# A change to a kernel

A Trainium2 kernel in raw Bass. Each change is traced through the code before it is run; then its result is given, and at the end why.

## The inputs

From the reference program:

~~~python
D_MODEL = 2048
BATCH = 1
SEQ = 512
DEPTH = 1
CTX_LEN = 256
GRID_W = 64
S5_WIDTH = 1024
S5_GROUP = 16
S5_GROUPS = S5_WIDTH // S5_GROUP
S5_STATE = 64
HY_WIDTH = 1024
HY_BANDS = 16
HY_POS_DIM = 1 + 2 * HY_BANDS
HY_HIDDEN = 64
HY_DECAY_TARGET = 1e-2
HY_FAST_PCT = 0.3
HY_SLOW_PCT = 1.5
SHORT_CONV = 3
D_FF = -(-8 * D_MODEL // (3 * 256)) * 256
IN_COLS = S5_WIDTH + 3 * HY_WIDTH + 2 * D_MODEL
N_ADA = 6
EPS = 1e-6
DT_MIN = 1e-3
DT_MAX = 1e-1
kernel_name = "hybrid_s5_hyena_prefix_dit_block"
~~~

The reference program's inputs, by name, type and shape:

~~~text
x: float32 [1, 512, 2048]
c: float32 [1, 2048]
ctx: float32 [1, 256, 2048]
c_ctx: float32 [2048]
w_ada: float32 [1, 2048, 12288]
b_ada: float32 [1, 12288]
norm_mix: float32 [1, 2048]
w_in: float32 [1, 2048, 8192]
s5_a_re: float32 [1, 2, 64, 64]
s5_a_im: float32 [1, 2, 64, 64]
s5_log_dt: float32 [1, 2, 64]
s5_b_re: float32 [1, 2, 64, 64, 16]
s5_b_im: float32 [1, 2, 64, 64, 16]
s5_c_re: float32 [1, 2, 64, 16, 64]
s5_c_im: float32 [1, 2, 64, 16, 64]
s5_d: float32 [1, 1024]
w_glu: float32 [1, 1024, 4096]
hy_conv_w: float32 [1, 3, 3072]
hy_conv_b: float32 [1, 3072]
hy_f1_w: float32 [1, 33, 64]
hy_f1_b: float32 [1, 64]
hy_f1_freq: float32 [1, 64]
hy_f2_w: float32 [1, 64, 64]
hy_f2_b: float32 [1, 64]
hy_f2_freq: float32 [1, 64]
hy_f3_w: float32 [1, 64, 2048]
hy_decay: float32 [1, 2, 1024]
hy_bias: float32 [1, 1024]
w_hy_out: float32 [1, 1024, 2048]
w_out: float32 [1, 2048, 2048]
norm_ffn: float32 [1, 2048]
w_ffn_in: float32 [1, 2048, 11264]
w_ffn_out: float32 [1, 5632, 2048]
norm_f: float32 [2048]
~~~

## The kernel

This version passes the check below. Parts that the changes do not touch are left out, as marked.

~~~python
import math
import numpy as np
import concourse.bass as bass
from concourse import mybir
P = 128
D = 2048
SEQ = 512
CTX = 256
GRID = 64
S5W = 1024
HYW = 1024
STATE = 64
# ... lines 13 to 18 left out
KT = D // P
# ... lines 20 to 41 left out
U_K = 4
# ... lines 43 to 81 left out
def block_kernel(nc, vecs_d, w_ac_d, w_ar_d, w_in_d, w_glu_d, w_hy_d, w_out_d, w_fi_d, w_fo_d, x_d, ctx_d,
# ... lines 83 to 109 left out
    ada = [at(f"ada_mix{j}", (24, 174, 190)[j], [P, KT, 2, P]) for j in range(3)]
# ... lines 111 to 118 left out
    c_raw = at("c_raw", 142, [P, KT, CTX])
# ... lines 120 to 202 left out
    s_vec, s_par, s_filt, s_dec, s_f3w, s_ctx = (sem(n) for n in
# ... lines 204 to 217 left out
    s_h1p, s_h1a, s_h1 = sem("filter_psum"), sem("filter_arg"), sem("filter_sin")
# ... lines 219 to 251 left out
    m_sg, m_free, m_sum, m_hi, m_lo = (sem(n) for n in
        ("glu_sigmoid", "merge_free", "merged_ready", "merged_hi_ready", "merged_lo_ready"))
    o_free = sem("out_free")
    s_acc = sem("acc_ready")
    s_hm, s_dg, s_rsb = sem("h2_scaled"), sem("rstd_diagonal"), sem("rstd_broadcast")
    fa_free, ft_rd, fh_rd, fl_rd = (sem(n) for n in
        ("ffn_a_free", "ffn_prod_ready", "ffn_hi_ready", "ffn_lo_ready"))
    fd_free = sem("ffn_out_free")
    o_rd, s_out = sem("out_ready"), sem("out_stored")
    gates_v = gates_d.rearrange("(g m) p t -> g m p t", g=2)
    u_v = u_d.rearrange("(g h) j c -> g h j c", h=GROUP)
    y_v = y_d.rearrange("(g h) j c -> g h j c", h=GROUP)
    def w_slice(n):
        if n < H_MRG:
            return w_in_d[n // 2][:, HU * (n % 2):HU * (n % 2) + HU]
        if n < H_OUT:
            m, r = PARTS[n - H_MRG]
            return w_hy_d[m] if r == 2 else w_glu_d[m][:, HU * r:HU * r + HU]
        m, r = (n - H_OUT) // 2, n % 2
        return w_out_d[m][:, HU * r:HU * r + HU]
    def ffn_slice(f):
        q, r = f // F_Q, f % F_Q
        if r < F_IN:
            return w_fi_d[F_IN * q + r]
        m, h = (r - F_IN) // 2, (r - F_IN) % 2
        return w_fo_d[KT * q + m][:, F_CUT * h:(F_CUT, UNIT2)[h]]
    def width(n):
        r = (n - N_HU) % F_Q - F_IN
        return HU if n < N_HU or r < 0 else (F_CUT, UNIT2 - F_CUT)[r % 2]
    def slot(n):
        return n % 3 if n < N_HU else (3, 1, 2, 0)[(n - N_HU) % 4]
    def row_slot(r):
        return r % 4 if r < N_WIDE else r % 2
    def row_loads(r):
        s = row_slot(r)
        return sum(row_slot(i) == s for i in range(r + 1)) + (NS // 2 if s >= 2 else 0)
    loads = [sum(slot(i) == slot(n) for i in range(n + 1)) for n in range(N_FFN)]
    with nc.Block() as block:
        @block.sync
        def _(sp):
            def x_in(g):
                sp.dma_start(x_raw[:, 4 * g:4 * g + 4, :], x_d[:, 4 * g:4 * g + 4, :]).then_inc(s_x[g], 16)
            def ada_mix(c):
                if c >= 3:
                    sp.wait_ge(am_used, c - 2)
                sp.dma_start(ada[c % 3][:, :, :, :].rearrange("p j s m -> p (j s m)"), w_ac_d[c]).then_inc(am_in[c % 3], 16)
            def tab_in(c):
                sp.dma_start(tab_f[c][:, :, :], tabk_d[c].rearrange("p (t k) -> p t k", t=4)).then_inc(s_tabf[c], 16)
            def weights(n):
                if n >= 3:
                    sp.wait_ge(w_used, n - 2)
# ... lines 303 to 327 stand in the diff
                weights(n)
            def gates_in(i):
                if i >= 2:
                    sp.wait_ge(m_sum, i - 1)
                sp.dma_start(gT[i % 2][:, :, :], gates_v[:, ORDER[i]].rearrange("g p t -> p g t")).then_inc(gt_in[i % 2], 16)
            for j in range(2 * N_FILL):
                weights(H_MRG + j)
            for b in range(2):
                sp.wait_ge(g_st[b], 16 * KT)
            sp.wait_ge(pq_ps, 8)
            for i in range(2):
                gates_in(i)
            n = H_MRG + 2 * N_FILL
            for i in range(KT):
                for r in range(3 if ORDER[i] >= N_FILL else 1):
                    weights(n)
                    n += 1
                if i >= 2:
                    gates_in(i)
            def ffn_weights(f):
                n = N_HU + f
                if f == 0:
                    sp.wait_ge(m_sum, KT)
                else:
                    sp.wait_ge(w_used, n - 3)
                sp.dma_start(hw_raw[slot(n)][:, 0:width(n)], ffn_slice(f)).then_inc(w_ld[slot(n)], 16)
            for n in range(H_OUT, N_HU):
                weights(n)
                if n == N_HU - 2:
                    sp.wait_ge(ada1_used, N_WIDE)
                    ffn_weights(0)
            for f in range(1, 4 * F_Q):
                ffn_weights(f)
            for g in range(8):
                sp.wait_ge(o_rd, 2 * (g + 1))
                sp.dma_start(out_d[2 * g:2 * g + 2].rearrange("k p t -> p k t"),
                             xacc[:, 2 * g:2 * g + 2, :]).then_inc(s_out, 16)
            sp.wait_ge(s_out, 128)
        @block.gpsimd
# ... lines 367 to 373 stand in the diff
                pool.dma_start(kf_d[f::2, cs, :, 512 * half:512 * half + 512].rearrange("g p c -> p g c"),
                               kfs[st % 2][:, :, :]).then_inc(kf_out[st % 2], 16)
            for j in range(2):
                pool.wait_ge(kf_out[j], 64)
            pool.wait_ge(am_used, KT)
            pool.dma_start(s5a[:, :, :], s5a_d).then_inc(s_par, 16)
            def b_slot(t):
                if t >= 2:
                    pool.wait_ge(bl_rd[1], t - 1)
                pool.dma_start(b_st[t % 2][:, :, :, :, :].rearrange("p k d g h -> p (k d g h)"), s5b_d[t]).then_inc(b_in[t % 2], 16)
            def c_slot(t):
                if t >= 2:
                    pool.wait_ge(cl_rd[1], t - 1)
                    pool.wait_ge(ld_rd, t - 1)
                pool.dma_start(c_st[t % 2][:, :, :].rearrange("p k h -> p (k h)"), s5c_d[t]).then_inc(c_in[t % 2], 16)
            b_slot(0)
            b_slot(1)
            def ada_in(r):
                if r >= 4:
                    pool.wait_ge(ada1_used, r - (3 if r < N_WIDE + 2 else 1))
                pool.dma_start(ada1m[row_slot(r)][:, :], w_ar_d[r]).then_inc(ada1_in[row_slot(r)], 16)
            for half in range(2):
                for b in range(2):
                    pool.wait_ge(u_out[b], 32 * (half + 1))
                if half:
                    pool.wait_ge(s_pow, 1)
                for j in range(CH):
                    r = GROUP * (CH - 1 - j)
                    pool.dma_start(U8[r:r + GROUP, 32 * half:32 * half + 32, :],
                                   u_v[32 * half:32 * half + 32, :, j, :].rearrange("g h c -> h g c")
                                   ).then_inc(u8_in[half], 16)
            for v in range(25):
                if v % 3 == 2:
                    pool.wait_ge(uh_rd, v // 3 + 1)
                    pool.dma_start(uh_d[v // 3], st_a[:, :]).then_inc(uh_out, 16)
                if v and v % 3 == 0:
                    pool.wait_ge(x0_rd, v // 3)
                    pool.dma_start(x0_d[v // 3 - 1], st_c[:, :]).then_inc(x0_out, 16)
                if v + 2 < NS:
                    b_slot(v + 2)
            pool.wait_ge(bl_rd[1], NS)
            c_slot(0)
            c_slot(1)
            pool.wait_ge(uh_out, 16 * ST)
            def toeplitz(t):
                pool.wait_ge(ld_rd, t + 1)
                pool.dma_start(l_d[t], Lst[t % 2][:, :]).then_inc(l_out, 16)
                if t + 2 < NS:
                    c_slot(t + 2)
                pool.wait_ge(l_out, 16 * (t + 1))
                if t >= 2:
# ... lines 425 to 463 left out
            for s in range(2):
                pool.dma_start(tg_raw[:, s, :, :, :].rearrange("p f e t -> p (f e t)"), tabs_d[2 + s]).then_inc(tg_in[s], 16)
            for n in range(2, 8):
                filter_spectrum(n)
            pool.wait_ge(pq_ps, 8)
            for r in range(62):
                if 2 <= r < 4:
                    pool.wait_ge(yv, 5 + r)
                ada_in(r)
            pool.wait_ge(w_used, H_OUT)
            pool.dma_start(postab2[:, :, :], postab_d).then_inc(s_pos, 16)
            for g in range(4):
                pool.dma_start(xacc[:, 4 * g:4 * g + 4, :], x_d[:, 4 * g:4 * g + 4, :]).then_inc(xa_in[g], 16)
                for r in range((62, 68, 80, 92)[g], (68, 80, 92, N_WIDE)[g]):
                    ada_in(r)
            for r in range(N_WIDE, 128):
                ada_in(r)
        @block.scalar
        def _(act):
            def split_hi(n):
                act.wait_ge(w_ld[slot(n)], 16 * loads[n])
                act.activation(hw_hi[slot(n)][:, 0:width(n)], hw_raw[slot(n)][:, 0:width(n)], ACT.Copy).then_inc(w_hi, 1)
            act.wait_ge(s_vec, 16)
            act.activation(silu_c[:, :, 0], vecs[:, V_C:V_C + KT], ACT.Silu)
            act.activation(silu_c[:, :, 1], vecs[:, V_CC:V_CC + KT], ACT.Silu).then_inc(s_silu, 1)
            def filter_sin(layer):
                act.wait_ge(s_h1a, layer + 1)
                for r in range(layer + 1):
                    ins = act.activation(fh[2 + layer][HID * r:HID * r + HID, :], fh[0][:, :], ACT.Sin)
                ins.then_inc(s_h1, 1)
            def square(k):
                if k >= 4:
                    act.wait_ge(s_squ, k - 3)
                if k >= KT:
                    act.wait_ge(s_xp, k - KT + 1)
                    act.activation(sqr[k % 4][:, :], x_raw[:, k - KT, :], ACT.Square).then_inc(s_sq, 1)
                else:
                    if k == 0:
                        act.wait_ge(s_ctx, 16)
                    act.activation(sqr[k % 4][:, 0:CTX], c_raw[:, k, :], ACT.Square).then_inc(s_sq, 1)
            def windows(t):
                if t >= 2:
                    act.wait_ge(s_tap, t - 1)
                for c in range(4):
                    act.activation(win[t % 2][c][:, :], decay[:, 512 * c:512 * c + 512], ACT.Exp,
                                   scale=vecs[:, V_NEGT + t:V_NEGT + t + 1]).then_inc(s_win, 1)
            def ada_rows(c):
                act.wait_ge(am_used, c + 1)
                act.activation(arow[c % 2][:, :], ps[6 + c % 2][:, 0:2 * P], ACT.Copy).then_inc(am_row, 1)
            def h_hi_tile(k):
                act.wait_ge(s_hv, k + 1)
                act.activation(h_hi[:, k, :], x_raw[:, k, :], ACT.Identity, bias=md[:, k, 0:1]).then_inc(s_hh, 1)
# ... lines 516 to 570 stand in the diff
                return ps[u if u < U_K else (6, 0, 1, 2)[u - U_K]]
            def c_bank(u):
                return ps[4 + u // 2][:, CTX * (u % 2):CTX * (u % 2) + CTX] if u < U_K else ps[(7, 4, 5, 3)[u - U_K]][:, 0:CTX]
            def store_u(u):
                b = u % 2
                act.wait_ge(w_used, max(2 * u + 2, 2 * U_K))
                if u >= 2:
                    act.wait_ge(u_out[b], 16 * (u // 2))
                act.activation(u_st[b][:, :, NC_CTX:], x_bank(u)[:, :].rearrange("p (c j) -> p j c", j=CH), ACT.Copy)
                act.activation(u_st[b][:, :, 0:NC_CTX], c_bank(u).rearrange("p (c j) -> p j c", j=CH),
                               ACT.Copy).then_inc(u_fa, 1)
                act.wait_ge(u_fa, u + 1)
                act.dma_start(u_d[P * u:P * u + P], u_st[b][:, :, :]).then_inc(u_out[b], 16)
            act.wait_ge(s_par, 16)
# ... lines 585 to 592 stand in the diff
                    act.wait_ge(lam_z, 2)
                    act.activation(lt[:, 7, :], lt[:, 5, :], ACT.Sin)
                    act.activation(lt[:, 8, :], lt[:, 6, :], ACT.Sin).then_inc(lam_s, 1)
                split_hi(2 * u + 3)
            def chunk_inputs(t):
                act.wait_ge(xs_ps, 2 * t + 2)
                for a in range(2):
                    for ri in range(2):
                        for d in range(2):
                            src = ps[2 + d][64 * ri:64 * ri + 64, 0:4 * NCH].rearrange("p (q a c) -> p a c q", a=2, c=NCH)[:, a]
                            dst = X[64 * a:64 * a + 64, :, ri, NPAIR * d + 2 * t:NPAIR * d + 2 * t + 2]
                            if d == 0:
                                act.activation(dst, src, ACT.Copy)
                            else:
                                act.activation(dst[:, 0:NC_CTX, :], src[:, NC_CTX - 1::-1, :], ACT.Copy)
                                ins = act.activation(dst[:, NC_CTX:NCH, :], src[:, NCH - 1:NC_CTX - 1:-1, :], ACT.Copy)
                ins.then_inc(xs_ev, 1)
            def input_matrices(t):
                for d in range(2):
                    act.wait_ge(bl_tr, 2 * t + d + 1)
                    act.activation(MT[d][:, :, :].rearrange("p a b -> p (a b)"), ps[4 + d][:, :], ACT.Copy).then_inc(mt_rd, 1)
            for v in range(24):
                u = U_H + v
                if v == 0:
                    store_u(U_H - 1)
                if 2 <= v < 18:
                    chunk_inputs(v - 2)
                split_hi(2 * u + 2)
                if 1 <= v < 17:
                    input_matrices(v - 1)
                split_hi(2 * u + 3)
            def gate_tile(g):
                b = g % 2
                act.wait_ge(w_used, 2 * (U_G + g) + 2)
                if g >= 2:
                    act.wait_ge(g_st[b], 16 * (g // 2))
                act.activation(gst[b][:, :], ps[b][:, :], ACT.Sigmoid).then_inc(g_free, 1)
                act.wait_ge(g_free, g + 1)
                act.dma_start(gates_d[g], gst[b][:, :]).then_inc(g_st[b], 16)
            def out_states(t):
                if t == 0:
                    act.wait_ge(rec_dn, 1)
                if t >= 2:
                    act.wait_ge(y_ps, t - 1)
                for d in range(2):
                    for a in range(2):
                        for ri in range(2):
                            src = X[64 * a:64 * a + 64, NC_CTX - 1:NCH - 1, ri, NPAIR * d + 2 * t:NPAIR * d + 2 * t + 2]
                            dst = XS[t % 2][64 * ri:64 * ri + 64, d, a::2, :]
                            ins = act.activation(dst if d == 0 else dst[:, :, ::-1], src.rearrange("p c q -> p q c"), ACT.Copy)
                ins.then_inc(xr_rd, 1)
            def transposed_u(q):
# ... lines 645 to 661 left out
            for g in range(32):
# ... lines 663 to 675 left out
                split_hi(2 * u + 2)
# ... lines 677 to 682 left out
                split_hi(2 * u + 3)
# ... lines 684 to 712 left out
            for q in range(4):
# ... lines 714 to 716 left out
                split_hi(n + 2)
# ... lines 718 to 728 left out
                split_hi(n + 3)
                if q % 2 == 0:
                    fill_gate(3 * q // 2)
                split_hi(n + 4)
# ... lines 733 to 740 left out
            for i in range(KT):
                split_hi(n + 2)
                if i:
                    merged_hi(i - 1)
                if ORDER[i] >= N_FILL:
                    split_hi(n + 3)
                    act.wait_ge(w_used, n + 2)
                    act.activation(S0[i % 2][:, :], ps[3 * (ORDER[i] % 2) + 1][:, :], ACT.Sigmoid).then_inc(m_sg, 1)
                    split_hi(n + 4)
                n += 3 if ORDER[i] >= N_FILL else 1
            merged_hi(KT - 1)
            for m in range(KT - 1):
                split_hi(H_OUT + 2 * m + 2)
                split_hi(H_OUT + 2 * m + 3)
# ... lines 755 to 758 left out
            for f in range(3):
                split_hi(N_HU + f)
            rms_sqrt(2)
            for k in range(KT):
# ... lines 763 to 765 left out
                if k == 3:
                    split_hi(N_HU + 3)
# ... lines 768 to 775 left out
            for q in range(4):
                for i in range(QTILES):
# ... lines 778 to 782 left out
                    if g:
                        split_hi(n + 3)
                    split_hi(n + 4)
                    if g:
                        ffn_silu(g, n + 2)
                    split_hi(n + 5)
                    split_hi(n + 6)
                for m in range(KT):
# ... lines 791 to 793 left out
                    for e in range(3, 5):
                        if n + e < N_FFN:
                            split_hi(n + e)
            rms_sqrt(3)
        @block.vector
        def _(dve):
# ... lines 800 to 830 left out
            def taps(t):
                w = win[t % 2]
                dve.wait_ge(f3_ps, 2 * t + 2)
                dve.wait_ge(s_win, 4 * t + 4)
                for c in range(4):
                    ins = tt(w[c][:, :], ps[c][:, :], w[c][:, :], MUL)
                if t == 0:
                    link(ins)
                    for c in range(2, 4):
                        dve.memset(w[c][0:1, :], 0.0)
                    for c in range(2):
                        ins = tt(w[c][0:1, :], w[c][0:1, :], hyb[0:1, 512 * c:512 * c + 512], ADD)
                ins.then_inc(f3_free, 1)
                dve.wait_ge(f3_free, t + 1)
                for half in range(2):
                    tt(taps_s[:, t, 512 * half:512 * half + 512], w[half][:, :], w[2 + half][:, :], ADD)
                    ins = tt(taps_d[:, t, 512 * half:512 * half + 512], w[half][:, :], w[2 + half][:, :], SUB)
                ins.then_inc(s_tap, 1)
            for j in range(4):
                ins = dve.memset(ps[4 + j][:, :], 0.0)
            ins.then_inc(s_pz, 1)
            dve.wait_ge(s_filt, 16)
            for layer in range(2):
                filter_argument(layer)
            dve.wait_ge(s_pos, 16)
            def mix_coefficients(c):
                dve.wait_ge(am_cmb, c + 1)
                ins = tt(md[:, c, :], ps[6 + c % 2][:, 2 * P:2 * P + 4], vecs[:, V_B4 + 4 * c:V_B4 + 4 * c + 4], ADD)
                link(ins)
                ts(mu[:, c, :], md[:, c, 2:4], 1.0, vecs[:, V_NM + c:V_NM + c + 1], ADD, MUL).then_inc(c_mod, 1)
                dve.wait_ge(c_mod, c + 1)
            def h_scaled(k):
                stt(x_raw[:, k, :], x_raw[:, k, :], mu[:, k, 0:1], rs_x[:, :], MUL, MUL).then_inc(s_hv, 1)
            def h_lo_tile(k):
                dve.wait_ge(s_hh, k + 1)
                stt(h_lo[:, k, :], x_raw[:, k, :], md[:, k, 0:1], h_hi[:, k, :].bitcast(F32), ADD, SUB).then_inc(s_hl, 1)
            def hc_scaled(k):
                if k == 0:
                    dve.wait_ge(s_squ, KT)
                stt(c_raw[:, k, :], c_raw[:, k, :], mu[:, k, 1:2], rs_c[:, :], MUL, MUL).then_inc(cv_, 1)
            def hc_lo_tile(k):
                dve.wait_ge(ch_, k + 1)
                stt(hc_lo[:, k, :], c_raw[:, k, :], md[:, k, 1:2], hc_hi[:, k, :].bitcast(F32), ADD, SUB).then_inc(cl_, 1)
            def block(k):
                h_scaled(k)
                hc_scaled(k)
                h_lo_tile(k)
                hc_lo_tile(k)
            def filter_fold(st):
                b = st % 2
                dve.wait_ge(kf_ps, st + 1)
                if st >= 2:
                    dve.wait_ge(kf_out[b], 16 * (st // 2))
                even, odd = ps[2 * b][:, :], kf_odd[b][:, :]
                link(dve.tensor_copy(odd, ps[2 * b + 1][:, :]))
                tt(kfs[b][:, 0, :], even, odd, ADD)
                tt(kfs[b][:, 1, :], even, odd, SUB).then_inc(kf_free, 1)
# ... lines 888 to 912 stand in the diff
                    link(ts(e, e, -0.5, 1.5, MUL, ADD))
                    link(tt(r, e, c, MUL))
# ... lines 915 to 931 stand in the diff
            L = [lt[:, j, :] for j in range(13)]
            def pole_angles():
                dve.wait_ge(lam_s, 1)
                tt(L[1], a_re, L[0], MUL).then_inc(lam_z, 1)
                link(tt(L[2], a_im, L[0], MUL))
                link(reduce_angle(L[5], L[4], L[2], 0.0))
                reduce_angle(L[6], L[4], L[2], math.pi / 2).then_inc(lam_z, 1)
            def pole_powers():
                dve.wait_ge(lam_s, 3)
                tt(lam_rr[:, 0, :], L[3], L[8], MUL)
                link(tt(lam_ii[:, 1, :], L[3], L[7], MUL))
                dve.tensor_copy(lam_rr[:, 1, :], lam_rr[:, 0, :])
                ts(lam_ii[:, 0, :], lam_ii[:, 1, :], -1.0, None, MUL)
                ts(L[9], lam_rr[:, 0, :], -1.0, None, ADD)
                tt(L[10], a_re, a_re, MUL)
                link(tt(L[11], a_im, a_im, MUL))
                link(tt(L[10], L[10], L[11], ADD))
                dve.reciprocal(L[10], L[10])
                tt(L[0], L[9], a_re, MUL)
                tt(L[1], lam_ii[:, 1, :], a_im, MUL)
                tt(L[2], lam_ii[:, 1, :], a_re, MUL)
                link(tt(L[3], L[9], a_im, MUL))
                tt(L[0], L[0], L[1], ADD)
                link(tt(L[2], L[2], L[3], SUB))
                tt(f_c[:, 0, :], L[0], L[10], MUL)
                tt(f_c[:, 1, :], L[2], L[10], MUL)
                dve.memset(pw[:, 0, 0, :], 1.0)
                dve.memset(pw[:, 1, 0, :], 0.0)
                dve.tensor_copy(pw[:, 0, 1, :], lam_rr[:, 0, :])
                link(dve.tensor_copy(pw[:, 1, 1, :], lam_ii[:, 1, :]))
                for k in range(2, CH + 1):
                    dst = pw[:, :, k, :] if k < CH else l8
                    tt(tmp2, pw[:, ::-1, k - 1, :], lam_ii[:, :, :], MUL)
                    link(tt(dst, pw[:, :, k - 1, :], lam_rr[:, :, :], MUL))
                    link(tt(dst, dst, tmp2, ADD))
            tmp2, l8 = lt[:, 9:11, :], lt[:, 11:13, :]
            def readout_powers():
                f = [f_c[:, ri, :].unsqueeze(1).to_broadcast([P, CH, NDG]) for ri in range(2)]
                for ri, op in enumerate((SUB, ADD)):
                    tt(pq[:, ri, 0:CH, :], pw[:, ri, :, :], f[0], MUL)
                    link(tt(pt[:, :, :], pw[:, 1 - ri, :, :], f[1], MUL))
                    tt(pq[:, ri, CH, :], l8[:, ri, :], f_c[:, 0, :], MUL)
                    link(tt(tmp2[:, ri, :], l8[:, 1 - ri, :], f_c[:, 1, :], MUL))
                    tt(pq[:, ri, 0:CH, :], pq[:, ri, 0:CH, :], pt[:, :, :], op)
                    link(tt(pq[:, ri, CH, :], pq[:, ri, CH, :], tmp2[:, ri, :], op))
                for a in range(2):
                    r = slice(64 * a, 64 * a + 64)
                    for ri in range(2):
                        dve.tensor_copy(lam8[r, 0, ri, :], l8[r, 0, a::2])
                        ts(lam8[r, 1, ri, :], l8[r, 1, a::2], (1.0, -1.0)[ri], None, MUL)
                ts(pq[64:128, 0, :, :], pq[64:128, 0, :, :], -1.0, None, MUL)
# ... lines 983 to 1002 left out
            for u in range(U_K, U_H):
                if u == U_K:
                    pole_angles()
                split_lo(2 * u + 2)
                if u == U_K + 1:
                    pole_powers()
                if u == U_K + 2:
# ... lines 1010 to 1368 left out
        @block.tensor
        def _(pe):
# ... lines 1371 to 1379 left out
            def x_tile(t):
                return lambda k: t[:, k, :]
            pe.wait_ge(s_cmod, 1)
            def sums(k):
                pe.wait_ge(s_sq, k + 1)
                bank, w = (5, CTX) if k < KT else (4, SEQ)
                mm(ps[bank][32 * (k % 4):32 * (k % 4) + 1, 0:w], ones[:, 0:1], sqr[k % 4][:, 0:w], start=k % KT < 4,
                   stop=k % KT >= KT - 4, skip_group_check=True, tile_position=(0, 32 * (k % 4))).then_inc(s_squ, 1)
            def taps(t):
                if t == 0:
                    pe.wait_ge(s_f3w, 16)
                    pe.wait_ge(s_h1, 2)
                else:
                    pe.wait_ge(f3_free, t)
                for c in range(4):
                    r = slice(HID * (c % 2), HID * (c % 2) + HID)
                    ins = mm(ps[c][:, :], fh[3][r, P * t:P * t + P], f3w[r, 512 * (c // 2):512 * (c // 2) + 512],
                             start=True, stop=True, tile_position=(HID * (c % 2), 0))
                    if c >= 2:
                        ins.then_inc(f3_ps, 1)
            def ada_mix(c):
                pe.wait_ge(am_in[c % 3], 16 * (c // 3 + 1))
                if c >= 2:
                    pe.wait_ge(c_mod, c - 1)
                for j in range(KT):
                    g = j % 4
                    ins = mm(ps[6 + c % 2][32 * g:32 * g + 2, 0:2 * P], silu_c[:, j, :],
                             ada[c % 3][:, j, :, :].rearrange("p s m -> p (s m)"), start=j < 4, stop=j >= KT - 4,
                             skip_group_check=True, tile_position=(0, 32 * g))
                ins.then_inc(am_used, 1)
            def mix_columns(c):
                pe.wait_ge(am_row, c + 1)
                for v in range(2):
                    ins = mm(ps[6 + c % 2][:, 2 * P + 2 * v:2 * P + 2 * v + 2], arow[c % 2][:, P * v:P * v + P],
                             vecs[:, V_SEL:V_SEL + 2], start=True, stop=True)
                ins.then_inc(am_cmb, 1)
            def spectrum_of_filter(st):
                cs, f, half = 1 - st // 4, st // 2 % 2, st % 2
                if st % 4 == 0:
                    pe.wait_ge(s_tabf[cs], 16)
                if st >= 2:
                    pe.wait_ge(kf_free, st - 1)
                for t in range(4):
                    ins = mm(ps[2 * (st % 2) + t // 2][:, :], tab_f[cs][:, t, P * f:P * f + P],
                             (taps_s, taps_d)[cs][:, t, 512 * half:512 * half + 512], start=t % 2 == 0, stop=t % 2 == 1)
                ins.then_inc(kf_ps, 1)
            pe.wait_ge(s_filt, 16)
            mm(ps[0][0:HID, :], f1w[:, :], feats[:, :], start=True, stop=True).then_inc(s_h1p, 1)
            pe.wait_ge(s_pz, 1)
            pe.wait_ge(s_silu, 1)
            ada_mix(0)
            pe.wait_ge(s_h1, 1)
# ... lines 1432 to 1469 stand in the diff
                        ins = mm(out, ones[:, :], dg[:, j, :], start=True, stop=True)
                    ins.then_inc(s_rsp, 1)
            def units_by_k(k):
                n, s = k // 2, slot(k // 2)
                pe.wait_ge(w_lo, n + 1)
                pe.wait_ge(s_hl, k + 1)
                pe.wait_ge(cl_, k + 1)
                for u in range(U_K):
                    c = slice((U_K * (k % 2) + u) * P, (U_K * (k % 2) + u + 1) * P)
                    wh, wl = hw_hi[s][:, c], hw_lo[s][:, c]
                    for j, (w, xt, ct_) in enumerate(((wh, h_hi, hc_hi), (wh, h_lo, hc_lo), (wl, h_hi, hc_hi))):
                        s0, s1 = k == 0 and j == 0, k == KT - 1 and j == 2
                        mm(ps[u][:, :], w, xt[:, k, :], start=s0, stop=s1)
                        ins = mm(ps[4 + u // 2][:, CTX * (u % 2):CTX * (u % 2) + CTX], w, ct_[:, k, :],
                                 start=s0 and u % 2 == 0, stop=s1, skip_group_check=True)
                if k % 2:
# ... lines 1486 to 1496 stand in the diff
                    ins = mm(bank[:, 400 + 8 * (g % 2) + j:401 + 8 * (g % 2) + j], accm[g % 2][:, P * j:P * j + P],
                             ones[:, 0:1], start=True, stop=True)
                ins.then_inc(acc1_red, 1)
            def half_unit(n, out, xh, xl, k0, first, last, nk=ST, each=None):
                pe.wait_ge(w_lo, n + 1)
                wh, wl = w_tile(hw_hi[slot(n)]), w_tile(hw_lo[slot(n)])
                for k in range(nk):
                    if each is not None:
                        pe.wait_ge(each[0], (each[1][k0 + k] if each[1] is PLACE else each[1] + k0 + k) + 1)
                    mm(out, wh(k), xh[:, k0 + k, :], start=first and k == 0, stop=False)
                    mm(out, wh(k), xl[:, k0 + k, :], start=False, stop=False)
                    ins = mm(out, wl(k), xh[:, k0 + k, :], start=False, stop=last and k == nk - 1)
                ins.then_inc(w_used, 1)
            def u_half(u, r):
                n, s = 2 * u + r, slot(2 * u + r)
                xb, cb = ps[(6, 0, 1, 2)[u - U_K]], ps[(7, 4, 5, 3)[u - U_K]]
                pe.wait_ge(w_lo, n + 1)
                if r == 0 and u > U_K:
                    pe.wait_ge(u_fa, (2, 4, 4)[u - U_K - 1])
                for k in range(ST):
                    kk = ST * r + k
                    wh, wl = w_tile(hw_hi[s])(k), w_tile(hw_lo[s])(k)
                    for j, (w, xt, ct_) in enumerate(((wh, h_hi, hc_hi), (wh, h_lo, hc_lo), (wl, h_hi, hc_hi))):
                        s0, s1 = kk == 0 and j == 0, kk == KT - 1 and j == 2
                        mm(xb[:, :], w, xt[:, kk, :], start=s0, stop=s1)
                        ins = mm(cb[:, 0:CTX], w, ct_[:, kk, :], start=s0, stop=s1)
                ins.then_inc(w_used, 1)
            for u in range(U_K, U_H):
                u_half(u, 0)
                u_half(u, 1)
            def input_transposes(t):
                for d in range(2):
                    pe.wait_ge(bl_rd[d], t + 1)
                    if t:
                        pe.wait_ge(mt_rd, 2 * t - 1 + d)
                    for g in range(4):
                        ins = pe.transpose(ps[4 + d][:, P * g:P * g + P], BL[d][:, g, :, :].rearrange("p j h -> p (j h)"),
                                           ident[:, :])
                    ins.then_inc(bl_tr, 1)
            def chunk_inputs(t):
                pe.wait_ge(u8_in[t // 8], 128)
                if t:
                    pe.wait_ge(xs_ev, t)
                for d in range(2):
                    pe.wait_ge(mt_rd, 2 * t + d + 1)
                    for g in range(4):
                        ins = mm(ps[2 + d][:, NCH * g:NCH * g + NCH], MT[d][:, g, :], U8[:, 4 * t + g, :], start=True, stop=True)
                    ins.then_inc(xs_ps, 1)
            for v in range(24):
                u = U_H + v
                pe.wait_ge(*((u_fa, U_H - 2 + v) if v < 2 else (hy_free, v - 1)))
# ... lines 1548 to 1838 left out
~~~

## The check

Each version is built for the chip and then run in the instruction-level simulator with its race detector on. The run must end, and the outputs must be finite and agree with the reference within bounds. A version can fail by a data race, a semaphore race, a deadlock, NaN or inf, wrong values, a read of memory that it has not written, or a refusal by the build. The simulator fills memory that was never written with NaN and refuses most reads of bytes that still belong to an earlier tile.

## Change 1, to the kernel above

~~~diff
--- before.py
+++ after.py
@@ -303,25 +303,26 @@
                 sp.dma_start(hw_raw[slot(n)][:, :], w_slice(n)).then_inc(w_ld[slot(n)], 16)
             sp.dma_start(filt[:, :], filt_d).then_inc(s_filt, 16)
             sp.dma_start(vecs[:, :], vecs_d).then_inc(s_vec, 16)
-            ada_mix(0)
             sp.dma_start(hyb[:, :], hyb_d).then_inc(s_dec, 16)
             sp.dma_start(decay[:, :], decay_d.to_broadcast([P, 2 * HYW])).then_inc(s_dec, 16)
             sp.dma_start(f3w[:, :], f3w_d).then_inc(s_f3w, 16)
-            ada_mix(1)
-            x_in(0)
-            x_in(1)
-            ada_mix(2)
-            x_in(2)
-            x_in(3)
+            for c in range(3):
+                ada_mix(c)
             tab_in(1)
             sp.dma_start(ident[:, :], ident_d).then_inc(s_id, 16)
             ada_mix(3)
+            ada_mix(4)
+            sp.dma_start(c_raw[:, :, :], ctx_d).then_inc(s_ctx, 16)
+            for g in range(4):
+                x_in(g)
             tab_in(0)
-            for c in range(4, 13):
+            for c in range(5, 11):
                 ada_mix(c)
             sp.wait_ge(s_squ, 2 * KT)
-            for c in range(13, 16):
-                weights(c - 13)
+            for c in range(11, 14):
+                weights(c - 11)
+                ada_mix(c)
+            for c in range(14, KT):
                 ada_mix(c)
             weights(3)
             for n in range(4, N_IN):
@@ -367,7 +368,6 @@
         def _(pool):
             pool.memset(ones[:, :], 1.0).then_inc(s_cmod, 1)
             pool.dma_start(postab[:, :, :], postab_d).then_inc(s_pos, 16)
-            pool.dma_start(c_raw[:, :, :], ctx_d).then_inc(s_ctx, 16)
             for st in range(8):
                 cs, f, half = 1 - st // 4, st // 2 % 2, st % 2
                 pool.wait_ge(kf_free, st + 1)
@@ -516,55 +516,51 @@
             def hc_hi_tile(k):
                 act.wait_ge(cv_, k + 1)
                 act.activation(hc_hi[:, k, :], c_raw[:, k, :], ACT.Identity, bias=md[:, k, 1:2]).then_inc(ch_, 1)
+            filter_sin(0)
             act.wait_ge(s_dec, 32)
             act.activation(decay[:, :], decay[:, :], ACT.Abs).then_inc(s_absd, 1)
-            filter_sin(0)
             act.wait_ge(s_absd, 1)
             windows(0)
             ada_rows(0)
             filter_sin(1)
             windows(1)
-            for k in range(4):
-                square(k)
             ada_rows(1)
-            for k in range(4, 8):
-                square(k)
             windows(2)
-            for k in range(8, KT):
-                square(k)
             ada_rows(2)
             ada_rows(3)
             windows(3)
-            for c in range(4, 7):
-                ada_rows(c)
+            ada_rows(4)
+            for k in range(KT):
+                square(k)
             for st in range(8):
-                if st < 4:
-                    for k in range(KT + 4 * st, KT + 4 * st + 4):
+                if 1 <= st < 5:
+                    for k in range(KT + 4 * st - 4, KT + 4 * st):
                         square(k)
-                if st == 3:
+                if st == 4:
                     act.wait_ge(s_squ, 2 * KT)
                     act.activation(ssr[:, 0:SEQ], ps[4][:, :], ACT.Copy)
                     act.activation(ssr[:, SEQ:SEQ + CTX], ps[5][:, 0:CTX], ACT.Copy).then_inc(s_row, 1)
-                ada_rows(7 + st)
-                if st == 4:
+                if st:
+                    ada_rows(4 + st)
+                if st == 5:
                     act.wait_ge(s_var, 1)
                     act.activation(rt6[:, 2, :], rt6[:, 1, :], ACT.Sqrt).then_inc(s_sqrt, 1)
-                if st == 5:
+                if st == 6:
                     act.wait_ge(s_rsp, 1)
                     act.activation(rs_x[:, :], ps[5][:, :], ACT.Copy).then_inc(s_rs, 1)
                     act.activation(rs_c[:, :], ps[4][:, 0:CTX], ACT.Copy).then_inc(s_rs, 1)
-                if st >= 6:
-                    h_hi_tile(st - 6)
-                    hc_hi_tile(st - 6)
+                if st == 7:
+                    h_hi_tile(0)
+                    hc_hi_tile(0)
             act.wait_ge(kf_free, 8)
             for n in range(3):
                 split_hi(n)
             for k in range(KT):
-                if k < KT - 2:
-                    h_hi_tile(k + 2)
-                    hc_hi_tile(k + 2)
-                if k == 0:
-                    ada_rows(15)
+                if k < KT - 1:
+                    h_hi_tile(k + 1)
+                    hc_hi_tile(k + 1)
+                if k < 4:
+                    ada_rows(12 + k)
                 if k >= 2 and k % 2 == 0:
                     split_hi(k // 2 + 2)
             def x_bank(u):
@@ -585,8 +581,11 @@
             act.activation(lt[:, 0, :], s5a[:, 2, :], ACT.Exp).then_inc(lam_s, 1)
             for u in range(U_K, U_H):
                 for e in range(U_K if u == U_K else 1):
+                    if e == 2:
+                        split_hi(2 * u + 2)
                     store_u(e if u == U_K else u - 1)
-                split_hi(2 * u + 2)
+                if u > U_K:
+                    split_hi(2 * u + 2)
                 if u == U_K:
                     act.wait_ge(lam_z, 1)
                     act.activation(lt[:, 3, :], lt[:, 1, :], ACT.Exp).then_inc(lam_s, 1)
@@ -888,25 +887,22 @@
             taps(0)
             mix_coefficients(0)
             mix_coefficients(1)
-            taps(1)
-            mix_coefficients(2)
-            mix_coefficients(3)
-            taps(2)
-            mix_coefficients(4)
-            taps(3)
-            mix_coefficients(5)
+            for t in range(1, 4):
+                taps(t)
+                mix_coefficients(t + 1)
             a, b, c, e, r = (rt6[:, j, :] for j in range(5))
             for st in range(8):
-                if st < 4:
-                    for k in range(4 * st, 4 * st + 4):
+                if 1 <= st < 5:
+                    for k in range(4 * st - 4, 4 * st):
                         position(k)
-                if st == 4:
+                if st == 5:
                     dve.wait_ge(s_ss, 1)
                     link(ts(a, ps[4][:, 0:6], 1.0 / D, EPS, MUL, ADD))
                     dve.reciprocal(b, a).then_inc(s_var, 1)
                 filter_fold(st)
-                mix_coefficients(6 + st)
-                if st == 4:
+                if st >= 2:
+                    mix_coefficients(3 + st)
+                if st == 5:
                     dve.wait_ge(s_sqrt, 1)
                     link(tt(e, c, c, MUL))
                     link(tt(e, e, a, MUL))
@@ -915,17 +911,16 @@
                     dve.wait_ge(s_id, 16)
                     for j in range(6):
                         ts(dg[:, j, :], ident[:, :], rt6[:, 4, j:j + 1], None, MUL).then_inc(s_dg, 1)
-                if st == 6:
+                if st == 7:
                     dve.wait_ge(s_rs, 2)
-                if st >= 6:
-                    block(st - 6)
+                    block(0)
             for n in range(3):
                 split_lo(n)
             for k in range(KT):
-                if k < 2:
-                    mix_coefficients(14 + k)
-                if k < KT - 2:
-                    block(k + 2)
+                if k < 5:
+                    mix_coefficients(11 + k)
+                if k < KT - 1:
+                    block(k + 1)
                 if k >= 2 and k % 2 == 0:
                     split_lo(k // 2 + 2)
             a_re, a_im = s5a[:, 0, :], s5a[:, 1, :]
@@ -1432,38 +1427,32 @@
             mm(ps[0][0:HID, :], f2w[:, :], fh[2][:, :], start=True, stop=True).then_inc(s_h1p, 1)
             ada_mix(1)
             taps(0)
-            for k in range(8):
+            mix_columns(0)
+            ada_mix(2)
+            mix_columns(1)
+            for t in range(1, 4):
+                taps(t)
+                if t < 3:
+                    ada_mix(t + 2)
+                mix_columns(t + 1)
+            for k in range(KT):
                 sums(k)
-            mix_columns(0)
-            mix_columns(1)
-            taps(1)
-            for k in range(8, KT):
-                sums(k)
-            ada_mix(2)
-            ada_mix(3)
-            taps(2)
-            mix_columns(2)
-            mix_columns(3)
-            ada_mix(4)
-            taps(3)
-            mix_columns(4)
-            ada_mix(5)
-            mix_columns(5)
-            ada_mix(6)
             pe.wait_ge(s_tap, 4)
             for st in range(8):
-                if st == 4:
+                if st == 5:
                     pe.wait_ge(s_row, 1)
                     for j in range(6):
                         ins = mm(ps[4][:, j:j + 1], ssr[:, P * j:P * j + P], vecs[:, V_SEL:V_SEL + 1], start=True, stop=True)
                     ins.then_inc(s_ss, 1)
                 spectrum_of_filter(st)
-                mix_columns(6 + st)
-                if st < 4:
-                    for k in range(KT + 4 * st, KT + 4 * st + 4):
+                if st >= 2:
+                    mix_columns(3 + st)
+                if 1 <= st < 5:
+                    for k in range(KT + 4 * st - 4, KT + 4 * st):
                         sums(k)
-                ada_mix(7 + st)
-                if st == 5:
+                if st:
+                    ada_mix(4 + st)
+                if st == 6:
                     for j in range(6):
                         pe.wait_ge(s_dg, j + 1)
                         out = ps[5][:, P * j:P * j + P] if j < 4 else ps[4][:, P * (j - 4):P * (j - 4) + P]
@@ -1486,11 +1475,11 @@
                     ins.then_inc(w_used, 1)
             pe.wait_ge(kf_free, 8)
             for k in range(KT):
-                if k < 2:
-                    mix_columns(14 + k)
+                if k < 5:
+                    mix_columns(11 + k)
                 units_by_k(k)
-                if k == 0:
-                    ada_mix(15)
+                if k < 4:
+                    ada_mix(12 + k)
             def ada_columns(g, bank):
                 pe.wait_ge(ada1_used, 16 * (g + 1))
                 for j in range(8):
~~~

### Trace

1. Hunks in order.
- SP start: `ada_mix(0..2)` are grouped after `f3w`. `c_raw` moves to SP after `ada_mix(4)`, followed by the four `x_in`. `tab_in(0)` comes later. The wait on `s_squ` now follows `ada_mix(10)`, and `weights(0..2)` interleave with `ada_mix(11..13)`, then 14 and 15.
- Pool: the `c_raw` load is removed.
- ACT: `filter_sin(0)` comes first, `ada_rows` and `square` are rescheduled, and one tile is done in the spectrum loop instead of two.
- ACT: `split_hi(10)` moves between `store_u(1)` and `store_u(2)`.
- DVE and PE: positions, sums, variance and rstd move one spectrum step later. The last five mix columns now stand in the k loop (banks 6, 7; `am_used`, `am_row`, `am_cmb`, `c_mod`).

2. Is every index c covered once and in order?
- PE `ada_mix`: 0, 1, 2, then t=1,2 give 3,4, st=1..7 give 5..11, k=0..3 give 12..15.
- ACT `ada_rows`: 0..4, then 5..11, then 12..15.
- PE `mix_columns`: 0, 1, then 2,3,4, st=2..7 give 5..10, k=0..4 give 11..15. DVE coefficients have the same split.
- All four lists have sixteen entries in ascending order, so each count wait names its own event.

3. Start-up order.
- After `s_vec` and the two Silu activations, ACT waits on `s_h1a` 1, from `filter_argument(0)`. That work needs the filter load and PE's first matmul, neither of which needs the Abs of `decay`. ACT then runs Abs, `windows(0)`, `ada_rows(0)` (`am_used` 1) and `filter_sin(1)`.
- PE `taps(0)` needs `s_h1` 2, which follows. `mix_columns(0)` needs `am_row` 1. `ada_mix(2)` needs `c_mod` 1, and DVE gives it after `taps(0)`. `mix_columns(1)` needs `am_row` 2; ACT reaches it after `windows(1)`, which has no `s_tap` wait.
- t=1: `taps(1)` needs `f3_free` 1, `ada_mix(3)` needs `c_mod` 2, and `mix_columns(2)` needs `am_row` 3. ACT supplies that after `windows(2)`, whose `s_tap` 1 is already given.
- t=3: `windows(3)` needs `s_tap` 2, then `ada_rows(4)` gives `am_row` 5 for `mix_columns(4)`. The squares start only after that. No cycle appears.

4. Could banks 6 and 7 collide? `ada_mix(c)` waits `c_mod` at c-1, so coefficient c-2 has been read from the same bank. `ada_rows(c)` waits `am_used` c+1, and `mix_columns(c)` waits `am_row` c+1 before its start flag touches the bank. `arow[c % 2]` is rewritten only after `ada_mix(c)`, hence after `mix_columns(c-2)`. Every reader of a bank is therefore ordered before its next writer.

5. Squares and sums.
- `square(0)` waits `s_ctx` 16, now raised by SP's load. SP reaches it after `ada_mix(4)`, which needs `am_used` 2, long available.
- k=16..31 fall in st=1..4 on ACT, PE and DVE. `square(16)` needs `s_xp` 1 (position 0 at DVE st=1) and `s_squ` 13. The last, 31, needs `s_xp` 16 and `s_squ` 28.
- ACT at st=4 waits `s_squ` 32, and PE's sums 28..31 precede `ada_mix(8)`, so PE can deliver. Bank 4 is then copied, and `s_row` 1 lets PE overwrite it at st=5.

6. Variance chain.
- DVE st=5 waits `s_ss`, raised before PE's `spectrum_of_filter(5)`. ACT st=5 does `ada_rows(9)`; its `ada_mix(9)` needs `c_mod` 8, coefficient 7, from DVE st=4. Then Sqrt gives `s_sqrt`.
- PE st=6 finds `kf_free` 5 and `am_row` 10 ready, `ada_mix(10)` needs coefficient 8, done before DVE's `s_sqrt` wait. Six `s_dg` follow, then ACT copies banks 5 and 4.
- DVE st=7 waits `s_rs` 2 before `block(0)`, and ACT st=7 does tile 0 after `ada_rows(11)`, whose `ada_mix(11)` needs coefficient 9. The chain resolves.

7. The k loop.
- k=0: PE `mix_columns(11)` has `am_row` 12. DVE takes coefficient 11 and `block(1)`. ACT does tile 1, then `ada_rows(12)` after PE's `ada_mix(12)`.
- k=1: `mix_columns(12)` needs `am_row` 13, which depends on `s_hv` 2 from DVE k=0. Available.
- k=3: `ada_mix(15)` needs `c_mod` 14, coefficient 13, DVE k=2. k=4: the last column.
- Tiles 1..15 are covered by `k + 1`.

8. SP against that loop.
- After `s_squ` 32, `ada_mix(11)` waits 9, 12 waits 10, 13 waits 11, 14 waits 12 (PE st=7), and 15 waits 13, which is `ada_mix(12)` at PE k=0. That unit needs only weight 0, already loaded.
- `weights(3)` then needs `w_used` 1, from k=1. DVE's `split_lo(3)` at k=2 comes after coefficient 13, which needs only PE up to `mix_columns(13)`. PE uses weight 3 at k=6. No deadlock.

9. Does a moved load hit live bytes? `weights(0)` formerly waited for `am_used` 10 plus `s_squ` 32; now 8 plus `s_squ` 32. In both versions all three ada slots can be in flight at that moment, so `hw_raw` cannot share them in the passing code. Spectrum 4 rather than 3 has now finished. `c_raw` at 142..158 KiB and `x_raw` were loaded earlier without a guard, and now land later.

10. Could a slot's longer life collide? Ada 13 and 14 (174..206 KiB) were read by PE st=6 and 7. They are now read at k=1 and 2, and ada 15 (24..40) at k=3. ACT formerly passed `ada_rows(14)` before `split_hi(0)`, so `hw_hi` or `hw_lo` there would have been legal before and would race now. Tiles 1..4 of the normalised inputs have the same exposure; tiles 5 and up follow coefficient 15. Those addresses are left out, so no overlap is shown. Pool's `wait_ge(am_used, KT)` still holds back the `s5a` load and the Pool loads after it until the last `ada_mix`.

11. `split_hi(10)` at e=2: `store_u(0)` has waited `w_used` 8, exactly what `weights(10)` needs, and slot 1's previous reader, weight 7, ended at that count. Weight 9 was split at k=14, so `w_hi` stays in order. Bank releases through `u_fa` 2 and 4 are still reached.

12. Compute operands keep their engines and dtypes, and DMA semaphores keep their awaited totals. The riskiest access is the late load and read of ada 13..15 beside new tile and split writes. Slot reuse closes by `sp.wait_ge(am_used, c - 2)`, while aliasing with hidden buffers remains the residual risk. The printed lines lead to a forecast of a pass.

Verdict before the run: it passes the check (chance of passing: 75 in 100).

### Result

The version passed the check. It also gave the right result on a Trainium2 chip.

## Why change 1 passed

A near version deadlocked:

~~~text
DeadlockException: Deadlock detected!
simulate(): machine quiescent with 54 timeline(s) still parked — deadlock:
  core 0 I-1338: parked on SemWait { wait: SyncWait { sync_type: semaphore, id: 149, ant_name: Some("kf_evac"), wait_mode: sem_ge_imm, wait_value: Some(1), wait_reg: None }, receive_overhead_ns: 8 }
  core 0 I-1961: parked on SemWait { wait: SyncWait { sync_type: semaphore, id: 118, ant_name: Some("ada_mix_used"), wait_mode: sem_ge_imm, wait_value: Some(3), wait_reg: None }, receive_overhead_ns: 8 }
[cut]
~~~

From that version to this one:

~~~diff
--- before.py
+++ after.py
@@ -1428,6 +1428,6 @@
             ada_mix(1)
             taps(0)
+            mix_columns(0)
             ada_mix(2)
-            mix_columns(0)
             mix_columns(1)
             for t in range(1, 4):
~~~

The tightest place is the start of PE's stream. Before its first matmul, `ada_mix(2)` runs `pe.wait_ge(c_mod, c - 1)`, so it needs `c_mod` 1. Only DVE's `mix_coefficients(0)` raises that, after `dve.wait_ge(am_cmb, c + 1)`, and only PE's `mix_columns(0)` raises `am_cmb` to 1. PE must therefore issue `mix_columns(0)` before it waits in `ada_mix(2)`. This version does so: `mix_columns(0)` stands directly before `ada_mix(2)`.

The near version had the two lines the other way round. PE waited for a count that depended on its own later instruction, so `am_used` stopped at 2 and nothing past `taps(0)` ran on PE.

The message shows the followers. The park on `ada_mix_used` at 3 fits ACT's `ada_rows(2)` or SP's `ada_mix(5)`; which of them is I-1961 is not printed. The park on `kf_evac` at 1 is likely Pool's `pool.wait_ge(kf_free, st + 1)` at `st` 0, since PE never reached a spectrum. The park on `c_mod` itself is not in the printed part of the message.

The later trips keep the same order: at t=1 `ada_mix(3)` needs `c_mod` 2, and `mix_columns(1)` already precedes it. The rule comes from the code's waits on an in-order PE stream, and the near run agrees with it.

The trace in hindsight. The forecast was right. Step 3 decided it: it placed `mix_columns(0)` before the wait of `ada_mix(2)` for `c_mod` 1 and followed the chain through DVE, the very order that the near version broke. The recount confirms `c_mod` 14 for `ada_mix(15)`, `w_used` 8 for `split_hi(10)` and `am_used` 12 for the load of ada 14.

Steps 9 and 10 rested on left-out buffer addresses, and step 3 on the left-out body of `filter_argument`. The pass settles the simulator's side of the doubt about ada 13 to 15 living longer beside tile and split writes: its race detector found no conflict. The right result on the chip agrees, though one correct run alone does not exclude a race.

To carry over. When the stages of a two-bank loop are reordered on one engine, check that the stage which releases a bank through another engine is issued before the same engine's wait for that bank, above all on the first trip.
